# A change to a kernel

A Trainium2 kernel in raw Bass. Each change is traced through the code before it is run; then its result is given, and at the end why.

## The inputs

From the reference program:

~~~python
D_MODEL = 1024
BATCH = 1
SEQ = 1024
DEPTH = 2
N_MEM = 256
EPS = 1e-6
CHUNK = 64
CONV_W = 4
GLA_HEADS = 4
GLA_DK = 64
GLA_DV = 128
GLA_KEY = GLA_HEADS * GLA_DK
GLA_VAL = GLA_HEADS * GLA_DV
GLA_GATE_RANK = 16
GLA_GATE_NORM = 16.0
LRU_WIDTH = D_MODEL // 2
LRU_BLOCKS = 4
LRU_BLOCK = LRU_WIDTH // LRU_BLOCKS
LRU_C = 8.0
AB_IN = 2 * GLA_KEY + 2 * GLA_VAL + GLA_GATE_RANK + 2 * LRU_WIDTH
AB_MIX = GLA_VAL + LRU_WIDTH
GDN_HEADS = 8
GDN_DK = 128
GDN_DV = 128
GDN_KEY = GDN_HEADS * GDN_DK
GDN_VAL = GDN_HEADS * GDN_DV
GDN_CONV_CH = 2 * GDN_KEY + GDN_VAL
GDN_IN = GDN_CONV_CH + GDN_VAL + 2 * GDN_HEADS
XA_HEADS = 4
XA_DH = D_MODEL // XA_HEADS
D_FF = 4 * D_MODEL
N_EVEN = (DEPTH + 1) // 2
N_ODD = DEPTH // 2
kernel_name = "hybrid_gla_rglru_gdn_memxattn_block"
F32 = jnp.float32
~~~

The reference program's inputs, by name, type and shape:

~~~text
x: float32 [1, 1024, 1024]
mem: float32 [1, 256, 1024]
mix_pre_g: float32 [2, 1024]
mix_post_g: float32 [2, 1024]
ab_w_in: float32 [1, 1024, 2576]
gla_gk_w2: float32 [1, 16, 256]
gla_gk_b: float32 [1, 256]
gla_norm_g: float32 [1, 128]
lru_conv_w: float32 [1, 4, 512]
lru_conv_b: float32 [1, 512]
lru_w_a: float32 [1, 4, 128, 128]
lru_b_a: float32 [1, 512]
lru_w_x: float32 [1, 4, 128, 128]
lru_b_x: float32 [1, 512]
lru_lambda: float32 [1, 512]
ab_w_out: float32 [1, 1024, 1024]
gdn_w_in: float32 [1, 1024, 4112]
gdn_conv_w: float32 [1, 4, 3072]
gdn_a_log: float32 [1, 8]
gdn_dt_bias: float32 [1, 8]
gdn_norm_g: float32 [1, 128]
gdn_w_out: float32 [1, 1024, 1024]
xa_pre_g: float32 [2, 1024]
xa_mem_g: float32 [2, 1024]
xa_post_g: float32 [2, 1024]
xa_w_q: float32 [2, 1024, 1024]
xa_w_kv: float32 [2, 1024, 2048]
xa_w_o: float32 [2, 1024, 1024]
mlp_pre_g: float32 [2, 1024]
mlp_post_g: float32 [2, 1024]
mlp_w1: float32 [2, 1024, 4096]
mlp_w2: float32 [2, 4096, 1024]
~~~

## The kernel

This version passes the check below. Parts that the changes do not touch are left out, as marked.

~~~python
from contextlib import ExitStack
import concourse.bass as bass
from concourse import mybir
F32 = mybir.dt.float32
F32R = mybir.dt.float32r
U8 = mybir.dt.uint8
ALU = mybir.AluOpType
ACT = mybir.ActivationFunctionType
AX_X = mybir.AxisListType.X
ds = bass.ds
P = 128
D = 1024
SEQ = 1024
KT = D // P
HALF = 512
N_MEM = 256
CH = 128
NCH = SEQ // CH
LEVELS = 7
EPS = 1e-6
GLA_H, GLA_DK = 4, 64
LRU_T = 4
# ... lines 23 to 27 left out
MLP_G, MLP_T = 8, 4
# ... lines 29 to 33 left out
N_COL = sum(k for _, k in VECTORS)
# ... lines 35 to 37 left out
        self.sem, self.names, self.next = sem, names.split(), 0
    def credit(self, eng):
        self.eng = eng
        eng.sem_inc(self.sem, self.AHEAD * len(self.names))
    def at(self, name, i=0):
        return (i + self.AHEAD) * len(self.names) + (self.names.index(name) + 1)
    def done(self, ins, name, i=None):
        assert self.names[self.next] == name, (self.names[self.next], name)
        self.next = (self.next + 1) % len(self.names)
        ins.then_inc(self.sem, 1)
        if i is not None:
            self.eng.wait_ge(self.sem, self.at(name, i))
class Chain:
    def __init__(self, eng, sem):
        self.eng, self.sem, self.base, self.k = eng, sem, 0, 0
# ... lines 53 to 56 left out
    def loop(self, n, per, body):
        base, self.k = self.base + self.k, 0
        with self.eng.Fori(0, n) as i:
            self.base = i * per + base if per else base
            body(i)
            assert self.k == per, (self.k, per)
        self.base, self.k = base + n * per, 0
class Plan:
    def __init__(self):
        self.banks, self.need = [], []
        self.slot, self.prev, self.nth, self.after, self.lag = [], [], [], [], []
        self.at, self.by_hand = {}, set()
        self.ring, self.last, self.held, self.count = 0, {}, {}, {}
    def unit(self, width=1):
        if width == 2:
            self.ring += self.ring % 2
        banks = tuple((self.ring + k) % 4 for k in range(width))
        self.ring += width
        self.need.append(max(self.last.get(b, -1) for b in banks))
        for b in banks:
# ... lines 77 to 82 stand in the diff
        self.prev.append(self.held.get(slot))
        self.held[slot] = n
        self.count[slot] = self.count.get(slot, 0) + 1
        self.nth.append(self.count[slot])
        self.after.append(None)
        self.lag.append(lag)
        return n
    def splits(self, u):
        return [n for n, p in enumerate(self.prev)
                if p is not None and self.after[p] + self.lag[p] == u and n not in self.by_hand]
def schedule():
    plan = Plan()
    def here(name):
        plan.at[name] = (len(plan.slot), len(plan.banks))
    def full(name, slots, extra=0):
        here(name)
        for s in slots:
            n = plan.block(s)
            plan.after[n] = plan.unit(2)
        for _ in range(extra):
            plan.unit(2)
    def group(name, slots):
        here(name)
        blocks = [plan.block(s) for s in slots]
        for _ in range(2):
# ... lines 108 to 114 stand in the diff
            group("mix1", (0, 1, 2, 3))
            full("mix1b", [n % 4 for n in range(4, 33)])
        group(f"out{layer}", ring)
        plan.by_hand.update(range(len(plan.slot) - 4, len(plan.slot)))
        here(f"kv{layer}")
# ... lines 120 to 124 left out
        for g in range(MLP_G):
            group(f"mlp{layer}.{g}", ring)
            here(f"mlp{layer}.{g}b")
            blocks = [plan.block(s, lag=1 if k == 3 else 2) for k, s in enumerate(ring)]
# ... lines 129 to 133 left out
def build(nc, xT, memT, wstream, lru_w, gk_w2, pvec_in, consts_in, masks_in, outT):
    plan = schedule()
    NB = len(plan.slot)
    base = (nc.sbuf_base + 63) // 64 * 64
    with ExitStack() as ctx:
        def place(name, offset, shape, dt):
            return nc.alloc_sbuf_tensor_at(name, shape, dt, offset=base + offset)
        def sem(name):
            return ctx.enter_context(nc.semaphore(name))
        UNIT = SEQ * 4
        WORK = 130880
# ... lines 145 to 148 left out
        whi = [place(f"whi{s}", at, [P, D], F32R) for s, at in enumerate(at_slot)]
        wraw = [place(f"wraw{s}", at + UNIT, [P, D], F32) for s, at in enumerate(at_slot)]
        wlo = [place(f"wlo{s}", at + UNIT, [P, D], F32R) for s, at in enumerate(at_slot)]
        consts = place("consts", 122880, [P, 3 * P], F32)
        masks = place("masks", 124416, [P, 2 * LEVELS + 2, P], U8)
        pvec = place("pvec", 126464, [P, N_COL + 2], F32)
        small = place("small", 127520, [P, 320], F32)
        sq = place("sq", 128800, [P, HALF], F32)
        work = place("work", WORK, [P, 20, SEQ], F32)
# ... lines 158 to 160 left out
        ps = ctx.enter_context(nc.psum_tensor("ps", [P, 8, HALF], F32))
        qkvz = nc.dram_tensor("qkvz", [4, GDN_H, P, SEQ], F32, kind="Internal").ap()
        ident, ones, tri = consts[:, 0:P], consts[:, P:2 * P], consts[:, 2 * P:3 * P]
        one_col, eps_col = pvec[:, N_COL:N_COL + 1], pvec[:, N_COL + 1:N_COL + 2]
        DIAG, COMPACT, CAUSAL = LEVELS, LEVELS + 1, 2 * LEVELS + 1
        def flat(ap):
            return ap.rearrange("p a n -> p (a n)")
        def unit(t, n=1):
            return flat(work[:, t:t + n, :])
# ... lines 170 to 177 left out
        def bank(b, n=1):
            return flat(ps[:, b:b + n, :])
        def out_of(u):
            return bank(plan.banks[u][0], len(plan.banks[u]))
        E = [slice(e * HALF, (e + 1) * HALF) for e in range(2)]
        def uh(t, e):
            return unit(t)[:, E[e]]
# ... lines 185 to 188 left out
        def col(name, k=0):
            return pvec[:, ds(k + COL[name], 1)]
# ... lines 191 to 194 left out
        SQ, SSQ, RSTD = 16, 18, 19
        w_in = [sem(f"w_in{s}") for s in range(4)]
        w_hi = sem("w_hi")
        w_split = sem("w_split")
        unit_done = sem("unit_done")
        evac = sem("evac")
# ... lines 201 to 214 left out
        xa_s, xa_t, xa_v, xa_max, xa_exp, xa_norm, xa_pt, xa_o = (
            sem(f"xa_{k}") for k in ("scores", "transposed", "weighted", "max", "exp", "norm", "pt", "out"))
        hid_hi, hid_ready = sem("hid_hi"), sem("hid_ready")
        gate_ready = sem("gate_ready")
        lru_conv, lru_lam, lru_in = sem("lru_conv"), sem("lru_lam"), sem("lru_in")
# ... lines 220 to 231 stand in the diff
        stored = [sem("stored0"), sem("stored1")]
        loaded = [[sem(f"loaded_{k}{g}") for k in "qkvz"] for g in range(2)]
# ... lines 234 to 238 left out
        ppe = [Steps(sem(f"gdn_prep_pe{g}"), "kt qt grow g vt z qk " + " ".join(f"q{n} t{n} x{n}" for n in inv))
               for g in range(2)]
        fpe = [Steps(sem(f"gdn_fin_pe{g}"), "ks vn su o") for g in range(2)]
        ope = [Steps(sem(f"gdn_out_pe{g}"), "ot") for g in range(2)]
        pact = [Steps(sem(f"gdn_prep_act{g}"), "kc eg E rk gt sq " + " ".join(f"q{n} t{n}" for n in inv) + " zd")
                for g in range(2)]
        fact = [Steps(sem(f"gdn_fin_act{g}"), "vn osq") for g in range(2)]
        oact = [Steps(sem(f"gdn_out_act{g}"), "ro hi") for g in range(2)]
        ppool = [Steps(sem(f"gdn_prep_pool{g}"), "LT qg kd") for g in range(2)]
        pdve = [Steps(sem(f"gdn_prep_dve{g}"), "m sc mn vb z at " + " ".join(f"z{n}" for n in inv)) for g in range(2)]
        fdve = [Steps(sem(f"gdn_fin_dve{g}"), "r st sv s ss") for g in range(2)]
        odve = [Steps(sem(f"gdn_out_dve{g}"), "o2 res lo") for g in range(2)]
        out_done = sem("out_done")
        HEADS = [(0, 0), (1, 0), (0, 1), (1, 1), (2, 0), (3, 0), (2, 1), (3, 1)]
        READY = {"mix0": 0, "out0": KT, "xq0": 2 * KT, "xo0": 4 * KT, "mlp0": 5 * KT, "mix1": 7 * KT, "xq1": 9 * KT,
                 "xo1": 11 * KT, "mlp1": 12 * KT}
        POST_A, POST_B, PRE_A, PRE_B = 2, 3, 4, 5
# ... lines 256 to 260 left out
        def in_lin(first, *shape):
            n = 1
            for k in shape:
                n *= k
            names = "abc"[:len(shape)]
            return lin[:, first:first + n].rearrange(f"p ({' '.join(names)}) -> p {' '.join(names)}",
                                                     **dict(zip(names, shape)))
# ... lines 268 to 282 stand in the diff
        def halves(ap, level):
            half = CH >> (level + 1)
            v = ap.rearrange("p h (n s t) -> p h n s t", s=2, t=half)
            return v[:, :, :, 0, :], v[:, :, :, 1, :]
        T64 = [(slice(64 * t, 64 * t + 64), slice(64 * t, 64 * t + 64)) for t in range(2)]
# ... lines 288 to 304 left out
        def gdn_slots(link, slot, per):
            slot(None, None, None, (0, 0))
            slot((0, 0), None, None, (1, 0))
            slot((1, 0), None, (0, 0), (0, 1))
            def body(i):
                slot((0, i + 1), (0, i), (1, i), (1, i + 1))
                slot((1, i + 1), (1, i), (0, i + 1), (0, i + 2))
# ... lines 312 to 327 stand in the diff
            def load(n, arrived=None):
                s = plan.slot[n]
                if plan.prev[n] is not None:
                    sp.wait_ge(unit_done, plan.after[plan.prev[n]] + 1)
# ... lines 332 to 335 left out
            for layer in range(2):
# ... lines 337 to 339 left out
                        sp.wait_ge(gpe.sem, gpe.at("tr", NCH - 1))
# ... lines 341 to 344 left out
                with sp.Fori(0, MLP_G - 1) as g:
                    for k in range(2 * MLP_T):
                        s = plan.slot[n1 + k]
                        sp.wait_ge(unit_done, per_u * g + (plan.after[plan.prev[n1 + k]] + 1))
# ... lines 349 to 351 left out
            for e in range(2):
                for t in range(KT):
                    sp.wait_ge(h_new, 80 + 8 * e + t + 1)
                    sp.dma_start(outT[:, t, E[e]], hh(t, e)).then_inc(out_done, 16)
# ... lines 356 to 381 stand in the diff
                pool.wait_ge(fpe[g].sem, fpe[g].at("o", p - 1))
                ppool[g].done(nc.gpsimd.tensor_tensor(un(18, g), un(4, g), un(0, g), ALU.mult), "qg")
                pool.wait_ge(pact[g].sem, pact[g].at("kc", p))
# ... lines 385 to 387 left out
            gpool.credit(pool)
            gprep.credit(pool)
            nc.gpsimd.memset(one_col, 1.0).then_inc(cols_set, 1)
# ... lines 391 to 401 stand in the diff
        @block.scalar
        def _(eng):
# ... lines 404 to 406 left out
            def met():
                eng.sem_inc(act_waits, 1)
# ... lines 409 to 414 left out
            def splits(u, arrived=0):
                for n in plan.splits(u):
                    if n >= count["split"]:
                        split_hi(n, arrived)
# ... lines 419 to 600 left out
                def body(g):
                    for k in range(24):
                        splits(u + k, 8 * MLP_T * g)
                        if k < 8:
                            hidden(u, k, h0 + 8, g, per)
# ... lines 606 to 631 left out
            def mixer0():
                ua, ub = plan.at["mix0a"][1], plan.at["mix0b"][1]
                R, I = (lambda t: lin[:, t * SEQ:(t + 1) * SEQ]), (lambda t: lin[:, (4 + t) * SEQ:(5 + t) * SEQ])
                def evacuate(u, out, func, **kw):
                    eng.wait_ge(unit_done, u + 1)
                    A(out, out_of(u), func, **kw).then_inc(evac, 1)
# ... lines 638 to 650 left out
                for hp in range(2):
# ... lines 652 to 658 left out
                    A(unit(18), unit(18), ACT.Ln, bias=one_col).then_inc(gk_log, 1)
                eng.wait_ge(lru_lam, 1)
                for t in range(LRU_T):
                    eng.wait_ge(lru_in, t + 1)
                    A(unit(t), R(t), ACT.Exp, scale=small[:, 300 + t:301 + t])
                    A(R(t), R(t), ACT.Tanh, scale=small[:, 304 + t:305 + t]).then_inc(lru_decay, 1)
                splits(ub + 1)
                splits(ub + 2)
                for t in range(LRU_T):
                    if t == 2:
# ... lines 669 to 718 stand in the diff
                    A(part(LRU_T + h, 0), unit(8 + h), ACT.Copy).then_inc(hi_ready, 1)
                split_hi(plan.at["out0"][0] + 3)
                eng.wait_ge(act_ready, 2 * KT)
            def mixer1():
# ... lines 723 to 730 left out
                def body(h, i=0):
# ... lines 732 to 777 left out
                    eng.wait_ge(pdve[g].sem, pdve[g].at("at", p - 1))
                    eng.wait_ge(ppool[g].sem, ppool[g].at("qg", p - 1))
                    eng.wait_ge(fpe[g].sem, fpe[g].at("ks", p - 1))
# ... lines 781 to 784 left out
                    eng.wait_ge(ppe[g].sem, ppe[g].at("kt", p))
# ... lines 786 to 888 left out
                output_squares(1, NCH - 1)
# ... lines 890 to 896 stand in the diff
            eng.dma_start(unit(10), lru_w).then_inc(lruw_in, 16)
            eng.dma_start(small[0:16, 0:256], gk_w2).then_inc(lruw_in, 16)
# ... lines 899 to 906 left out
            A(small[:, 284:288], small[:, 284:288], ACT.Exp, scale=-1.0).then_inc(lam_exp, 1)
# ... lines 908 to 916 left out
        def _(eng):
            V = nc.vector
            TT, TS, STT = V.tensor_tensor, V.tensor_scalar, V.scalar_tensor_tensor
            link = Chain(eng, dve_chain)
            count = {"sq": 0, "adds": 0, "normed": 0, "split": 0}
            def met():
                eng.sem_inc(dve_waits, 1)
# ... lines 924 to 929 left out
            def splits(u, before=0):
                for n in plan.splits(u):
                    if n >= count["split"]:
                        split_lo(n, before)
# ... lines 934 to 1083 left out
                def output(i):
                    h, e = HEADS[i]
                    eng.wait_ge(xa_v, k8 + i + 1)
                    V.tensor_copy(work[:, 2 * h:2 * h + 2, E[e]], ps[:, 6:8, :]).then_inc(xa_o, 1)
# ... lines 1088 to 1158 left out
                def scaled(u, k, g=0, per=0):
                    t, e = k % 4, k // 4
                    eng.wait_ge(unit_done, per * g + (u + k + 1))
                    STT(out=hidf[:, t, 1, E[e]], in0=out_of(u + k), scalar=0.0, in1=uh(RSTD, e), op0=ALU.max,
                        op1=ALU.mult).then_inc(evac, 1)
# ... lines 1164 to 1208 left out
                def body(g):
                    group(g, u, h0 + 8)
                    for k in range(16):
                        splits(u + 8 + k, 2 * MLP_T * g)
                        total(u, k, g, per)
# ... lines 1214 to 1243 left out
            def decay_rates():
# ... lines 1245 to 1250 left out
                TS(small[:, 304:308], small[:, 288:292], LRU_C, None, ALU.mult).then_inc(lru_lam, 1)
            def mixer0():
                ua = plan.at["mix0a"][1]
                R, I = (lambda t: lin[:, t * SEQ:(t + 1) * SEQ]), (lambda t: lin[:, (4 + t) * SEQ:(5 + t) * SEQ])
                normalised(1)
# ... lines 1256 to 1261 stand in the diff
                for t in range(LRU_T):
                    scaled(ua + t, unit(8 + t % 2))
                    eng.wait_ge(evac, ua + t + 1)
                    convolve(unit(8 + t % 2), unit(t), lambda k: col("lru_conv_w", 4 * t + k), col("lru_conv_b", t),
# ... lines 1266 to 1271 left out
                for t in range(LRU_T):
                    eng.wait_ge(evac, ua + 9 + 2 * t + 2)
# ... lines 1274 to 1285 left out
                def lru_gains(t):
                    eng.wait_ge(lru_decay, t + 1)
                    link(TT(unit(18), unit(t), unit(t), ALU.mult))
                    STT(out=R(t), in0=unit(18), scalar=1.0, in1=R(t), op0=ALU.add, op1=ALU.mult) \
                        .then_inc(lru_gain, 1)
                    eng.wait_ge(lru_gain, t + 1)
                def lru_scan(t):
                    eng.wait_ge(lru_root, t + 1)
                    link(TT(I(t), I(t), R(t), ALU.mult))
                    link(V.tensor_tensor_scan(R(t), unit(t), I(t), 0.0, ALU.mult, ALU.add))
# ... lines 1296 to 1348 stand in the diff
                    V.tensor_copy(part(t, 0), unit(t)).then_inc(hi_ready, 1)
                    eng.wait_ge(hi_ready, n0 + t + 1)
                    TT(part(t, 1), unit(t), part(t, 0).bitcast(F32), ALU.subtract).then_inc(act_ready, 1)
# ... lines 1352 to 1360 stand in the diff
                        .then_inc(act_ready, 1)
                split_lo(plan.at["out0"][0] + 3)
            def mixer1():
                u, u0 = plan.at["mix1"][1], plan.at["mix1b"][1]
                def fresh(k):
                    splits(u + k)
                    eng.wait_ge(unit_done, u + k + 1)
                    TT(uh((0, 1, 10, 8)[k % 4], k // 4), out_of(u + k), uh(RSTD, k // 4), ALU.mult).then_inc(evac, 1)
# ... lines 1369 to 1380 left out
                def scaled(u, out, i=0):
                    splits(u, 4 * i)
                    eng.wait_ge(unit_done, 4 * i + (u + 1))
                    TT(out, out_of(u), unit(RSTD), ALU.mult).then_inc(evac, 1)
                def body(h, i=0):
# ... lines 1386 to 1500 left out
                def state(g, c):
                    on_pe(fpe[g], "o", c)
                    for k in range(4):
                        s = hd(15, g)[:, k, :]
                        last = STT(out=s, in0=s, scalar=gs[g]["egs"][:, k:k + 1], in1=gb(g, 0)[:, k * P:(k + 1) * P],
                                   op0=ALU.mult, op1=ALU.add)
                    fdve[g].done(last, "s")
# ... lines 1508 to 1571 left out
                state(1, NCH - 1)
                output_squares(1, NCH - 1)
                result_lo(0, NCH - 1)
                output_scaled(1, NCH - 1)
# ... lines 1576 to 1582 stand in the diff
                split_lo(n)
            first_lo()
            eng.wait_ge(mask_in, 16)
            link(V.tensor_copy(masks[:], unit(14, 2).rearrange("p (m n) -> p m n", n=P)))
# ... lines 1587 to 1595 left out
        def _(eng):
            mm, tr = nc.tensor.matmul, nc.tensor.transpose
            link = Chain(eng, None)
            def met():
                eng.sem_inc(pe_waits, 1)
# ... lines 1601 to 1659 left out
            def transposes(out, src, n):
                for h in range(n):
                    last = tr(out[:, h, :], src[:, h, :], ident)
                return last
# ... lines 1664 to 1774 left out
            def mlp(layer):
# ... lines 1776 to 1795 left out
                def body(g):
                    up(n, u, g, per)
                    down(n + 4, u + 8, h0 + 8, g, per)
# ... lines 1799 to 1804 left out
            def mixer0():
# ... lines 1806 to 1811 left out
                for t in range(LRU_T):
                    eng.wait_ge(lru_conv, t + 1)
                    for k in range(2):
# ... lines 1815 to 1820 left out
                        last.then_inc(unit_done, 1)
                for hp in range(2):
                    u = ua + 9 + 2 * LRU_T + hp
                    eng.wait_ge(evac, plan.need[u] + 1)
                    for half in range(2):
                        at = slice(half * HALF, (half + 1) * HALF)
                        last = mm(out_of(u)[:, at], small[0:16, hp * P:(hp + 1) * P], unit(11)[0:16, at], start=True,
# ... lines 1828 to 1884 stand in the diff
                n0, u0 = plan.at["mix1b"]
                for k in range(3):
                    both_halves(n0 + k, u0 + k)
                eng.wait_ge(evac, u0 + 1)
                transposes(heads_of(bank(4, 2)), heads(7), NCH).then_inc(ba_t, 1)
# ... lines 1890 to 1892 left out
                mm(bank(6)[:, 0:64], tri, unit(9)[:, 512:576], start=True, stop=True).then_inc(ba_cum, 1)
# ... lines 1894 to 1899 left out
                K, R, M, AT, Z, S, VN, KD, QG = (heads(t) for t in (1, 9, 10, 11, 13, 15, 16, 17, 18))
# ... lines 1901 to 1908 left out
                def decays(g, p):
# ... lines 1910 to 1958 left out
                def output(g, c, first):
                    on(fdve[g], "s", c - 1)
                    for h in H[g][first:first + 2]:
                        o = gb(g, 3)[:, (h % 4) * P:(h % 4 + 1) * P]
                        mm(o, QG[:, h, :], S[:, h, :], start=True, stop=False)
                        last = mm(o, AT[:, h, :], VN[:, h, :], start=False, stop=True)
                    if first:
                        fpe[g].done(last, "o")
# ... lines 1967 to 2063 left out
                units([(n + 3, u + 3)], 0)
                for g in range(2):
# ... lines 2066 to 2072 stand in the diff
            for layer in range(2):
                if layer:
# ... lines 2075 to 2078 left out
def host_arrays(x):
    import numpy as np
    def block(w):
        full = np.zeros((D, P), w.dtype)
        full[:, :w.shape[1]] = w
        return full.reshape(KT, P, P).transpose(1, 0, 2).reshape(P, D)
    def blocks(w):
        return [block(w[:, n:n + P]) for n in range(0, w.shape[1], P)]
    def vector(v):
# ... lines 2088 to 2094 stand in the diff
        if layer:
            w = x["gdn_w_in"][0]
# ... lines 2097 to 2106 left out
        for g in range(MLP_G):
            rows = slice(g * MLP_T * P, (g + 1) * MLP_T * P)
# ... lines 2109 to 2120 left out
    for level in range(LEVELS):
# ... lines 2122 to 2128 left out
    masks = np.stack(levels + [np.eye(P, dtype=bool)] + compact + [levels[-1].T, tok[:, None] <= tok[None, :]], axis=1)
# ... lines 2130 to 2147 left out
~~~

## The check

Each version is built for the chip and then run in the instruction-level simulator with its race detector on. The run must end, and the outputs must be finite and agree with the reference within bounds. A version can fail by a data race, a semaphore race, a deadlock, NaN or inf, wrong values, a read of memory that it has not written, or a refusal by the build. The simulator fills memory that was never written with NaN and refuses most reads of bytes that still belong to an earlier tile.

## Change 1, to the kernel above

~~~diff
--- before.py
+++ after.py
@@ -77,6 +77,11 @@
             self.last[b] = len(self.banks)
         self.banks.append(banks)
         return len(self.banks) - 1
+    def fixed(self, bank):
+        self.need.append(self.last.get(bank, -1))
+        self.last[bank] = len(self.banks)
+        self.banks.append((bank,))
+        return len(self.banks) - 1
     def block(self, slot, lag=1):
         n = len(self.slot)
         self.slot.append(slot)
@@ -108,7 +113,12 @@
             for n in blocks:
                 plan.after[n] = plan.unit()
     full("mix0a", [n % 3 for n in range(9)], extra=2 * LRU_T + 2)
-    full("mix0b", [n % 3 for n in range(9, 21)])
+    full("mix0b", [n % 3 for n in range(9, 17)])
+    here("mix0g")
+    for k in range(17, 21):
+        n = plan.block(k % 3)
+        for _ in range(2):
+            plan.after[n] = plan.fixed(7)
     for layer in range(2):
         ring = (1, 2, 0, 3) if layer else (0, 1, 2, 3)
         if layer:
@@ -220,12 +230,16 @@
         lam_exp, lru_decay, lru_gain, lru_root, lru_y = (sem("lam_exp"), sem("lru_decay"), sem("lru_gain"),
                                                          sem("lru_root"), sem("lru_y"))
         gk_log, gk_part, gk_cum = sem("gk_log"), sem("gk_part"), sem("gk_cum")
-        gprep = Steps(sem("gla_prep"), "sub")
-        gpool = Steps(sem("gla_pool"), "E")
-        gsel = Steps(sem("gla_select"), "m0 L0 m1 L1 m2 L2 m3 L3 S")
-        gexp = Steps(sem("gla_exp"), "exp stage")
-        gev = Steps(sem("gla_evac"), "tr o")
-        gpe = Steps(sem("gla_pe"), "tr L0 L1 L2 L3 o s")
+        gprep = Steps(sem("gla_prep"), "a b")
+        gpool = Steps(sem("gla_pool"), "a b")
+        gexp = Steps(sem("gla_exp"), "a b")
+        gsel = Steps(sem("gla_select"), "q L0 L1 L2 L3")
+        gstate = Steps(sem("gla_state"), "S")
+        gev = Steps(sem("gla_evac"), "tr")
+        gout = Steps(sem("gla_out"), "o")
+        gpe = Steps(sem("gla_pe"), "L0 L1 L2 tr L3")
+        gfin = Steps(sem("gla_fin_pe"), "o s")
+        sig_ready, sig_done = sem("sig_ready"), sem("sig_done")
         o_sq, o_stat, o_ln, o_rstd, o_n = (sem(f"o_{k}") for k in ("sq", "stat", "ln", "rstd", "n"))
         conv_done, silu_done = sem("conv_done"), sem("silu_done")
         z_used = sem("z_used")
@@ -268,15 +282,13 @@
         W2, W4 = 2 * CH, 4 * CH
         gla = {
             "E": [in_lin(j * 9 * W2, 9, 2, CH) for j in range(2)],
-            "QZ": [in_lin(18 * W2 + j * W4, 4, CH) for j in range(2)],
-            "AT": in_lin(18 * W2 + 2 * W4, 4, CH),
-            "ktok": in_lin(18 * W2 + 3 * W4, 2, CH),
-            "vtok": in_lin(19 * W2 + 3 * W4, 4, CH),
-            "S": in_lin(19 * W2 + 4 * W4, 2, P),
-            "VS": [in_lin(20 * W2 + (4 + j) * W4, 4, CH) for j in range(2)],
-            "KS": [unit(18)[:, j * W2:(j + 1) * W2].rearrange("p (h n) -> p h n", h=2) for j in range(2)],
-            "QS": [unit(18)[:, (2 + j) * W2:(3 + j) * W2].rearrange("p (h n) -> p h n", h=2) for j in range(2)],
-            "decay": [small[:, 308 + 2 * j:310 + 2 * j].unsqueeze(2) for j in range(2)],
+            "QE": [in_lin(18 * W2 + j * W2, 2, CH) for j in range(2)],
+            "AT": [in_lin(20 * W2 + j * W4, 4, CH) for j in range(2)],
+            "ktok": in_lin(20 * W2 + 2 * W4, 2, CH),
+            "vtok": in_lin(21 * W2 + 2 * W4, 4, CH),
+            "S": in_lin(21 * W2 + 3 * W4, 2, P),
+            "sig": unit(18)[:, 0:HALF],
+            "decay": [small[:, 308 + 2 * j:310 + 2 * j].unsqueeze(2) for j in range(4)],
         }
         gs = [{name: small[:, 192 + 48 * g + 4 * k:196 + 48 * g + 4 * k] for k, name in
                enumerate(("rk", "sq", "g", "bt", "brk", "egt", "nb", "nbeg", "egs", "oss", "ro", "eq"))} for g in range(2)]
@@ -312,16 +324,6 @@
             link.loop(NCH - 2, per, body)
             slot((0, NCH - 1), (0, NCH - 2), (1, NCH - 2), (1, NCH - 1))
             slot((1, NCH - 1), (1, NCH - 2), (0, NCH - 1), None)
-        def chunks(link, prepare, finish, per):
-            prepare(0, 0)
-            def body(i):
-                for j in range(2):
-                    prepare(2 * i + (j + 1), 1 - j)
-                    finish(2 * i + j, j)
-            link.loop(NCH // 2 - 1, per, body)
-            prepare(NCH - 1, 1)
-            finish(NCH - 2, 0)
-            finish(NCH - 1, 1)
         block = ctx.enter_context(nc.Block())
         @block.sync
         def _(sp):
@@ -356,26 +358,33 @@
             sp.wait_ge(out_done, 16 * 2 * KT)
         @block.gpsimd
         def _(pool):
-            def gla_prepare(c, j):
+            def gla_decays(c):
                 tt = nc.gpsimd.tensor_tensor
-                e, b = gla["E"][j], work[:, 16:18, ds(c * CH, CH)]
-                pool.wait_ge(gpe.sem, gpe.at("o", c - 2))
+                e, b = gla["E"][c % 2], work[:, 16:18, c * CH:(c + 1) * CH]
+                pool.wait_ge(gpe.sem, gpe.at("L3", c - 2))
                 for level in range(LEVELS):
                     b_lo, b_up = halves(b, level)
                     e_lo, e_up = halves(e[:, level], level)
                     ref = b_lo[:, :, :, b_lo.shape[3] - 1:b_lo.shape[3]].to_broadcast(list(b_lo.shape))
                     tt(e_lo, ref, b_lo, ALU.subtract)
-                    tt(e_up, b_up, ref, ALU.subtract)
-                gprep.done(tt(e[:, 7], b[:, :, CH - 1:CH].to_broadcast([P, 2, CH]), b, ALU.subtract), "sub")
-                q, k = (work[:, t:t + 2, ds(c * CH, CH)] for t in (4, 6))
-                pool.wait_ge(gexp.sem, gexp.at("exp", c))
-                if isinstance(c, int):
-                    pool.wait_ge(evac, plan.at["mix0b"][1] + 12)
+                    last = tt(e_up, b_up, ref, ALU.subtract)
+                    if level == 3:
+                        gprep.done(last, "a")
+                gprep.done(tt(e[:, 7], b[:, :, CH - 1:CH].to_broadcast([P, 2, CH]), b, ALU.subtract), "b")
+            def gla_operands(c):
+                tt = nc.gpsimd.tensor_tensor
+                e = gla["E"][c % 2]
+                q, k = (work[:, t:t + 2, c * CH:(c + 1) * CH] for t in (12, 14))
+                pool.wait_ge(gexp.sem, gexp.at("a", c))
                 for level in range(LEVELS):
+                    if level == 4:
+                        pool.wait_ge(gexp.sem, gexp.at("b", c))
                     e_lo, e_up = halves(e[:, level], level)
                     tt(e_lo, e_lo, halves(k, level)[0], ALU.mult)
-                    tt(e_up, e_up, halves(q, level)[1], ALU.mult)
-                gpool.done(tt(e[:, 7], e[:, 7], k, ALU.mult), "E")
+                    last = tt(e_up, e_up, halves(q, level)[1], ALU.mult)
+                    if level == 3:
+                        gpool.done(last, "a")
+                gpool.done(tt(e[:, 7], e[:, 7], k, ALU.mult), "b")
             def gdn(p, g):
                 pool.wait_ge(pact[g].sem, pact[g].at("E", p))
                 ppool[g].done(nc.gpsimd.tensor_tensor(hd(5, g), hd(6, g), every(tri, 4), ALU.mult), "LT")
@@ -391,11 +400,14 @@
             nc.gpsimd.memset(eps_col, EPS).then_inc(cols_set, 1)
             pool.wait_ge(gk_cum, 2 * NCH)
             pool.wait_ge(lru_y, LRU_T)
-            for j in range(2):
-                gla_prepare(j, j)
-            with pool.Fori(1, NCH // 2) as i:
-                for j in range(2):
-                    gla_prepare(2 * i + j, j)
+            gla_decays(0)
+            pool.wait_ge(evac, plan.at["mix0b"][1] + 4)
+            for c in range(NCH):
+                if c + 1 < NCH and c < 1:
+                    gla_decays(c + 1)
+                gla_operands(c)
+                if 1 <= c < NCH - 1:
+                    gla_decays(c + 1)
             with pool.Fori(0, NCH) as p:
                 for g in range(2):
                     gdn(p, g)
@@ -669,50 +681,64 @@
                         splits(ub + 3)
                     eng.wait_ge(lru_gain, t + 1)
                     A(R(t), R(t), ACT.Sqrt).then_inc(lru_root, 1)
-                for t in range(GLA_H):
-                    splits(ub + 4 + t)
-                    eng.wait_ge(evac, ub + 4 + t + 1)
-                    A(unit(12 + t), unit(12 + t), ACT.Silu).then_inc(gate_ready, 1)
-                splits(ub + 8)
-                splits(ub + 9)
+                splits(ub + 4)
+                splits(ub + 5)
                 nc.scalar.preload_act_table_set("natural_log_exp_and_others")
                 eng.wait_ge(lru_y, LRU_T)
-                def prepare(c, j):
-                    e, vs, ks = gla["E"][j], gla["VS"][j], gla["KS"][j]
-                    eng.wait_ge(gpe.sem, gpe.at("L3", c - 2))
-                    eng.wait_ge(gprep.sem, gprep.at("sub", c))
-                    eng.wait_ge(gsel.sem, gsel.at("S", c - 2))
-                    A(e[:, 0:8], e[:, 0:8], ACT.Exp)
-                    A(e[:, 8], work[:, 16:18, ds(c * CH, CH)], ACT.Exp)
-                    gexp.done(A(gla["decay"][j], work[:, 16:18, ds(c * CH + (CH - 1), 1)], ACT.Exp), "exp", c)
-                    if isinstance(c, int) and c == 0:
-                        eng.wait_ge(evac, ub + 12)
-                    met()
-                    A(vs, work[:, 8:12, ds(c * CH, CH)], ACT.Copy)
-                    A(gla["QS"][j], work[:, 4:6, ds(c * CH, CH)], ACT.Copy)
-                    gexp.done(A(ks, work[:, 6:8, ds(c * CH, CH)], ACT.Copy), "stage", c)
-                def finish(c, j):
+                ug = plan.at["mix0g"][1]
+                def decays(c):
+                    e, at = gla["E"][c % 2], slice(c * CH, (c + 1) * CH)
+                    eng.wait_ge(gprep.sem, gprep.at("a", c))
+                    gexp.done(A(e[:, 0:4], e[:, 0:4], ACT.Exp), "a")
+                    eng.wait_ge(gsel.sem, gsel.at("q", c - 2))
+                    A(e[:, 8], work[:, 16:18, at], ACT.Exp)
+                    A(gla["decay"][c % 4], work[:, 16:18, (c + 1) * CH - 1:(c + 1) * CH], ACT.Exp)
+                    eng.wait_ge(gprep.sem, gprep.at("b", c))
+                    gexp.done(A(e[:, 4:8], e[:, 4:8], ACT.Exp), "b")
+                def token_major(c):
                     eng.wait_ge(gpe.sem, gpe.at("tr", c))
                     A(gla["ktok"], bank(5)[:, 0:2 * P].rearrange("p (h n) -> p h n", h=2), ACT.Copy)
-                    gev.done(A(gla["vtok"], bank(4).rearrange("p (h n) -> p h n", h=4), ACT.Copy), "tr", c)
-                    eng.wait_ge(gpe.sem, gpe.at("o", c))
-                    met()
-                    gev.done(A(work[:, 8:12, ds(c * CH, CH)], bank(6).rearrange("p (h n) -> p h n", h=4), ACT.Copy),
-                             "o", c)
-                chunks(link, prepare, finish, 0)
+                    gev.done(A(gla["vtok"], bank(4).rearrange("p (h n) -> p h n", h=4), ACT.Copy), "tr")
+                def output(c):
+                    eng.wait_ge(gfin.sem, gfin.at("o", c))
+                    gout.done(A(work[:, 8:12, c * CH:(c + 1) * CH], bank(6).rearrange("p (h n) -> p h n", h=4), ACT.Copy),
+                              "o")
+                def gate(c):
+                    t, e = c // 2, c % 2
+                    eng.wait_ge(evac, ug + c + 1)
+                    eng.wait_ge(sig_done, c)
+                    link(A(gla["sig"], uh(4 + t, e), ACT.Exp, scale=-1.0))
+                    link(A(gla["sig"], gla["sig"], ACT.Ln, bias=one_col))
+                    A(gla["sig"], gla["sig"], ACT.Exp, scale=-1.0).then_inc(sig_ready, 1)
+                decays(0)
+                splits(ub + 6)
+                decays(1)
+                splits(ub + 7)
+                splits(ub + 8)
+                for c in range(NCH + 1):
+                    if c:
+                        output(c - 1)
+                    if c < NCH:
+                        token_major(c)
+                    if c:
+                        gate(c - 1)
+                        if c < NCH:
+                            splits(ug + c)
+                    if c + 2 < NCH:
+                        decays(c + 2)
                 for n in range(3):
                     split_hi(plan.at["out0"][0] + n)
-                eng.wait_ge(gsel.sem, gsel.at("S", NCH - 1))
+                eng.wait_ge(gstate.sem, gstate.at("S", NCH - 1))
                 eng.dma_start(hres[:], xT).then_inc(x_in, 16)
-                eng.wait_ge(gev.sem, gev.at("o", NCH - 1))
+                eng.wait_ge(gout.sem, gout.at("o", NCH - 1))
                 for h in range(GLA_H):
-                    A(unit(4 + h), unit(8 + h), ACT.Square).then_inc(o_sq, 1)
+                    A(unit(12 + h), unit(8 + h), ACT.Square).then_inc(o_sq, 1)
                 for h in range(GLA_H):
                     eng.wait_ge(o_stat, h + 1)
-                    A(unit(4 + h), bank(4 + 2 * (h % 2), 2), ACT.Ln, scale=1.0 / P, bias=eps_col).then_inc(o_ln, 1)
+                    A(unit(12 + h), bank(4 + 2 * (h % 2), 2), ACT.Ln, scale=1.0 / P, bias=eps_col).then_inc(o_ln, 1)
                 eng.wait_ge(o_ln, GLA_H)
                 for h in range(GLA_H):
-                    A(unit(4 + h), unit(4 + h), ACT.Exp, scale=-0.5).then_inc(o_rstd, 1)
+                    A(unit(12 + h), unit(12 + h), ACT.Exp, scale=-0.5).then_inc(o_rstd, 1)
                 eng.wait_ge(act_ready, KT + LRU_T)
                 for h in range(GLA_H):
                     eng.wait_ge(o_n, h + 1)
@@ -890,7 +916,7 @@
                 output_rms(1, NCH - 1)
                 result_hi(1, NCH - 1)
                 split_hi(plan.at["out1"][0] + 3)
-            for s in (gexp, gev, *pact, *fact, *oact):
+            for s in (gexp, gev, gout, *pact, *fact, *oact):
                 s.credit(eng)
             for t in range(KT):
                 eng.dma_start(hres[:, t, :], xT[:, t, :]).then_inc(x_tile_in[t], 16)
@@ -1256,6 +1282,8 @@
                 ub = plan.at["mix0b"][1]
                 def scaled(u, out, factor=1.0):
                     splits(u)
+                    evacuate(u, out, factor)
+                def evacuate(u, out, factor=1.0):
                     eng.wait_ge(unit_done, u + 1)
                     STT(out=out, in0=out_of(u), scalar=factor, in1=unit(RSTD), op0=ALU.mult, op1=ALU.mult) \
                         .then_inc(evac, 1)
@@ -1296,53 +1324,79 @@
                     eng.wait_ge(gate_ready, t + 1)
                     TT(unit(t), R(t), unit(4 + t), ALU.mult).then_inc(lru_y, 1)
                 eng.wait_ge(evac, ub)
-                scaled(ub, unit(8))
+                scaled(ub, unit(12), float(GLA_DK) ** -0.5)
                 gla_gate(0)
-                scaled(ub + 1, unit(9))
+                scaled(ub + 1, unit(13), float(GLA_DK) ** -0.5)
                 gla_gate(1)
+                for t in (0, 1):
+                    scaled(ub + 2 + t, unit(14 + t))
+                    lru_gains(2 * t)
+                    lru_gains(2 * t + 1)
+                for t in (0, 1):
+                    scaled(ub + 4 + t, unit(8 + t))
+                    lru_scan(2 * t)
+                    lru_scan(2 * t + 1)
+                eng.wait_ge(lru_y, LRU_T)
+                for buf in (*gla["AT"], gla["S"]):
+                    link(V.memset(buf, 0.0))
                 for t in (2, 3):
-                    scaled(ub + t, unit(8 + t))
-                    lru_gains(2 * t - 4)
-                    lru_gains(2 * t - 3)
-                for t in range(GLA_H):
-                    scaled(ub + 4 + t, unit(12 + t))
-                    lru_scan(t)
-                eng.wait_ge(lru_y, LRU_T)
-                for buf in (*gla["QZ"], gla["AT"], gla["S"]):
-                    link(V.memset(buf, 0.0))
-                for t in range(2):
-                    scaled(ub + 8 + t, unit(4 + t), float(GLA_DK) ** -0.5)
-                for t in range(2):
-                    scaled(ub + 10 + t, unit(6 + t))
+                    evacuate(ub + 4 + t, unit(8 + t))
+                splits(ub + 6)
+                splits(ub + 7)
+                splits(ub + 8)
                 eng.wait_ge(gk_cum, 2 * NCH)
-                eng.wait_ge(evac, ub + 12)
+                eng.wait_ge(evac, ub + 8)
                 n0 = KT
-                def finish(c, j):
-                    at4 = gla["AT"].rearrange("p (a b) n -> p a b n", a=2)
-                    qz = gla["QZ"][j].rearrange("p (h r) n -> p h r n", r=2)
-                    eng.wait_ge(gexp.sem, gexp.at("exp", c))
-                    for par in range(2):
-                        rows = slice(64 * par, 64 * par + 64)
-                        TT(qz[rows, :, par, :], gla["E"][j][rows, 8], work[rows, 4:6, ds(c * CH, CH)], ALU.mult)
-                    eng.wait_ge(gpe.sem, gpe.at("o", c - 1))
-                    for pair in range(4):
-                        eng.wait_ge(gpe.sem, gpe.at(f"L{pair}", c))
-                        met()
-                        for lv in range(2):
-                            mask = masks[:, 2 * pair + lv, :].unsqueeze(1).unsqueeze(1).to_broadcast([P, 2, 2, CH])
-                            data = ps[:, 2 * (pair % 2):2 * (pair % 2) + 2, lv * W2:(lv + 1) * W2] \
-                                .rearrange("p a (b n) -> p a b n", b=2)
-                            gsel.done(V.copy_predicated(at4, mask, data), f"L{pair}" if lv else f"m{pair}", c)
-                            if not lv:
-                                met()
-                    eng.wait_ge(gpe.sem, gpe.at("s", c))
-                    eng.wait_ge(gsel.sem, gsel.at("S", c - 1))
+                ug = plan.at["mix0g"][1]
+                def decayed_queries(c):
+                    eng.wait_ge(gexp.sem, gexp.at("b", c))
+                    eng.wait_ge(gfin.sem, gfin.at("o", c - 2))
+                    gsel.done(TT(gla["QE"][c % 2], gla["E"][c % 2][:, 8], work[:, 12:14, c * CH:(c + 1) * CH], ALU.mult),
+                              "q")
+                def select(c, pair):
+                    at4 = gla["AT"][c % 2].rearrange("p (a b) n -> p a b n", a=2)
+                    eng.wait_ge(gpe.sem, gpe.at(f"L{pair}", c))
+                    for lv in range(2):
+                        mask = masks[:, 2 * pair + lv, :].unsqueeze(1).unsqueeze(1).to_broadcast([P, 2, 2, CH])
+                        data = ps[:, 2 * (pair % 2):2 * (pair % 2) + 2, lv * W2:(lv + 1) * W2] \
+                            .rearrange("p a (b n) -> p a b n", b=2)
+                        copy = V.copy_predicated(at4, mask, data)
+                        if not lv:
+                            link(copy)
+                    gsel.done(copy, f"L{pair}", c)
+                def state(c):
+                    eng.wait_ge(gfin.sem, gfin.at("s", c))
                     for hp in range(2):
                         s = gla["S"][:, hp, :]
-                        last = STT(out=s, in0=s, scalar=gla["decay"][j][:, hp, :], in1=bank(7)[:, hp * P:(hp + 1) * P],
-                                   op0=ALU.mult, op1=ALU.add)
-                    gsel.done(last, "S", c)
-                link.loop(NCH // 2, 0, lambda i: [finish(2 * i + j, j) for j in range(2)])
+                        last = STT(out=s, in0=s, scalar=gla["decay"][c % 4][:, hp, :],
+                                   in1=bank(5)[:, W2 + hp * P:W2 + (hp + 1) * P], op0=ALU.mult, op1=ALU.add)
+                    gstate.done(last, "S")
+                def gate(c):
+                    t, e = c // 2, c % 2
+                    eng.wait_ge(unit_done, ug + c + 1)
+                    TT(uh(4 + t, e), bank(7), uh(RSTD, e), ALU.mult).then_inc(evac, 1)
+                def gated(c):
+                    t, e = c // 2, c % 2
+                    eng.wait_ge(sig_ready, c + 1)
+                    TT(uh(4 + t, e), uh(4 + t, e), gla["sig"], ALU.mult).then_inc(sig_done, 1)
+                for c in range(NCH + 1):
+                    if c < NCH:
+                        decayed_queries(c)
+                        select(c, 0)
+                    if c:
+                        gate(c - 1)
+                    if c < NCH:
+                        select(c, 1)
+                    if c:
+                        state(c - 1)
+                        if c < NCH:
+                            splits(ug + c)
+                    if c < NCH:
+                        select(c, 2)
+                    if c:
+                        gated(c - 1)
+                    if c < NCH:
+                        select(c, 3)
                 for n in range(3):
                     split_lo(plan.at["out0"][0] + n)
                 for t in range(LRU_T):
@@ -1352,9 +1406,9 @@
                 for h in range(GLA_H):
                     eng.wait_ge(o_rstd, h + 1)
                     o = unit(8 + h)
-                    link(STT(out=o, in0=o, scalar=col("gla_norm_g"), in1=unit(4 + h), op0=ALU.mult, op1=ALU.mult))
-                    eng.wait_ge(gate_ready, LRU_T + h + 1)
-                    TT(o, o, unit(12 + h), ALU.mult).then_inc(o_n, 1)
+                    link(STT(out=o, in0=o, scalar=col("gla_norm_g"), in1=unit(12 + h), op0=ALU.mult, op1=ALU.mult))
+                    eng.wait_ge(sig_done, 2 * h + 2)
+                    TT(o, o, unit(4 + h), ALU.mult).then_inc(o_n, 1)
                 for h in range(GLA_H):
                     eng.wait_ge(hi_ready, n0 + LRU_T + h + 1)
                     TT(part(LRU_T + h, 1), unit(8 + h), part(LRU_T + h, 0).bitcast(F32), ALU.subtract) \
@@ -1576,7 +1630,7 @@
                 result(1, NCH - 1)
                 result_lo(1, NCH - 1)
                 split_lo(plan.at["out1"][0] + 3)
-            for s in (gsel, *pdve, *fdve, *odve):
+            for s in (gsel, gstate, *pdve, *fdve, *odve):
                 s.credit(eng)
             eng.wait_ge(const_in, 32)
             for n in range(3):
@@ -1828,57 +1882,86 @@
                                   stop=True)
                     last.then_inc(unit_done, 1)
                 nb, ub = plan.at["mix0b"]
-                for k in range(12):
+                for k in range(8):
                     both_halves(nb + k, ub + k)
-                def chunk(c, j):
-                    e, ks, q = gla["E"][j], gla["KS"][j], gla["QS"][j]
-                    eng.wait_ge(gpool.sem, gpool.at("E", c))
-                    eng.wait_ge(gexp.sem, gexp.at("stage", c))
+                ng, ug = plan.at["mix0g"]
+                eng.wait_ge(evac, ub + 8)
+                def pair(c, p):
+                    e, at = gla["E"][c % 2], slice(c * CH, (c + 1) * CH)
+                    if p == 0:
+                        eng.wait_ge(gpool.sem, gpool.at("a", c))
+                        eng.wait_ge(gexp.sem, gexp.at("b", c))
+                    if p == 2:
+                        eng.wait_ge(gpool.sem, gpool.at("b", c))
+                    eng.wait_ge(gsel.sem, gsel.at(f"L{(p + 2) % 4}", c if p >= 2 else c - 1))
+                    for lv in range(2):
+                        level = 2 * p + lv
+                        for h in range(GLA_H):
+                            par, hp = h % 2, h // 2
+                            rows = slice(64 * par, 64 * par + 64)
+                            lhs = e[rows, level, hp, :] if level < DIAG else work[rows, 14 + hp, at]
+                            rhs = e[rows, level, hp, :] if level < DIAG else work[rows, 12 + hp, at]
+                            to = lv * W2 + hp * CH
+                            last = mm(ps[:, 2 * (p % 2) + par, to:to + CH], lhs, rhs, start=True, stop=True)
+                    gpe.done(last, f"L{p}")
+                def token_major(c):
                     eng.wait_ge(gev.sem, gev.at("tr", c - 1))
-                    transposes(bank(4).rearrange("p (h n) -> p h n", h=4), gla["VS"][j], 4)
-                    gpe.done(transposes(bank(5)[:, 0:W2].rearrange("p (h n) -> p h n", h=2), e[:, 7], 2), "tr")
-                    for pair in range(4):
-                        if pair < 2:
-                            eng.wait_ge(gsel.sem, gsel.at(f"L{pair + 2}", c - 1))
-                        else:
-                            eng.wait_ge(gsel.sem, gsel.at(f"L{pair - 2}", c))
-                        for lv in range(2):
-                            level = 2 * pair + lv
-                            for h in range(GLA_H):
-                                par, hp = h % 2, h // 2
-                                rows = slice(64 * par, 64 * par + 64)
-                                lhs = e[rows, level, hp, :] if level < DIAG else ks[rows, hp, :]
-                                rhs = e[rows, level, hp, :] if level < DIAG else q[rows, hp, :]
-                                at = lv * W2 + hp * CH
-                                last = mm(ps[:, 2 * (pair % 2) + par, at:at + CH], lhs, rhs, start=True, stop=True)
-                        gpe.done(last, f"L{pair}")
+                    eng.wait_ge(gstate.sem, gstate.at("S", c - 1))
+                    transposes(bank(5)[:, 0:W2].rearrange("p (h n) -> p h n", h=2), gla["E"][c % 2][:, 7], 2)
+                    gpe.done(transposes(bank(4).rearrange("p (h n) -> p h n", h=4),
+                                        work[:, 8:12, c * CH:(c + 1) * CH], 4), "tr")
+                def output(c):
                     eng.wait_ge(gev.sem, gev.at("tr", c))
-                    eng.wait_ge(gsel.sem, gsel.at("S", c - 1))
+                    eng.wait_ge(gstate.sem, gstate.at("S", c - 1))
                     eng.wait_ge(gsel.sem, gsel.at("L3", c))
+                    eng.wait_ge(gout.sem, gout.at("o", c - 1))
                     for h in range(GLA_H):
                         par, hp = h % 2, h // 2
+                        rows = slice(64 * par, 64 * par + 64)
                         o = bank(6)[:, h * CH:(h + 1) * CH]
-                        mm(o, gla["S"][:, hp, :], gla["QZ"][j][:, h, :], start=True, stop=False)
-                        last = mm(o, gla["vtok"][:, h, :], gla["AT"][:, 2 * par + hp, :], start=False, stop=True)
-                    gpe.done(last, "o")
+                        mm(o, gla["S"][rows, hp, :], gla["QE"][c % 2][rows, hp, :], start=True, stop=False)
+                        last = mm(o, gla["vtok"][:, h, :], gla["AT"][c % 2][:, 2 * par + hp, :], start=False, stop=True)
+                    gfin.done(last, "o")
                     for h in range(GLA_H):
                         par, hp = h % 2, h // 2
-                        last = mm(ps[64 * par:64 * par + 64, 7, hp * P:(hp + 1) * P],
+                        last = mm(ps[64 * par:64 * par + 64, 5, W2 + hp * P:W2 + (hp + 1) * P],
                                   gla["ktok"][:, hp, 64 * par:64 * par + 64], gla["vtok"][:, h, :], start=True,
                                   stop=True)
-                    gpe.done(last, "s")
-                def body(i):
-                    for j in range(2):
-                        chunk(2 * i + j, j)
-                link.loop(NCH // 2, 0, body)
-                eng.wait_ge(gsel.sem, gsel.at("S", NCH - 1))
+                    gfin.done(last, "s")
+                def gate(c, kts):
+                    n, u = ng + c // 2, ug + c
+                    s = plan.slot[n]
+                    if kts[0] == 0:
+                        eng.wait_ge(w_split, n + 1)
+                        if c:
+                            eng.wait_ge(evac, plan.need[u] + 1)
+                    for kt in kts:
+                        for hl, xp in ((0, 0), (0, 1), (1, 0)):
+                            last = mm(out_of(u), (wlo if hl else whi)[s][:, kt * P:(kt + 1) * P], act[:, kt, xp, E[c % 2]],
+                                      start=kt == hl == xp == 0, stop=kt == KT - 1 and hl == 1)
+                    if kts[-1] == KT - 1:
+                        last.then_inc(unit_done, 1)
+                for c in range(NCH + 1):
+                    if c < NCH:
+                        pair(c, 0)
+                        pair(c, 1)
+                        gate(c, (0, 1))
+                    if c:
+                        output(c - 1)
+                    if c < NCH:
+                        pair(c, 2)
+                        gate(c, (2, 3))
+                        token_major(c)
+                        pair(c, 3)
+                        gate(c, (4, 5, 6, 7))
+                eng.wait_ge(gstate.sem, gstate.at("S", NCH - 1))
                 for h in range(GLA_H):
                     eng.wait_ge(o_sq, h + 1)
                     if h >= 2:
                         eng.wait_ge(o_ln, h - 1)
                     for half in range(2):
                         at = slice(half * HALF, (half + 1) * HALF)
-                        last = mm(bank(4 + 2 * (h % 2), 2)[:, at], ones, unit(4 + h)[:, at], start=True, stop=True)
+                        last = mm(bank(4 + 2 * (h % 2), 2)[:, at], ones, unit(12 + h)[:, at], start=True, stop=True)
                     last.then_inc(o_stat, 1)
             def mixer1():
                 first_half("mix1", 2, [None, {3: lambda: stat(2, PRE_B)}])
@@ -2066,7 +2149,7 @@
                     on(odve[g], "lo", NCH - 1)
                 for k in range(4):
                     units([(n + k, u + 4 + k)], 1, after={3: lambda: mem_stat_(1)} if k == 0 else None)
-            for s in (gpe, *ppe, *fpe, *ope):
+            for s in (gpe, gfin, *ppe, *fpe, *ope):
                 s.credit(eng)
             eng.wait_ge(const_in, 32)
             mixer0()
@@ -2088,7 +2171,7 @@
         return v.reshape(-1, P).T
     w_in, stream = x["ab_w_in"][0], []
     q, k, v, g, lr, lx, lg = np.split(w_in, [256, 512, 1024, 1536, 1552, 2064], axis=1)
-    stream += blocks(lx) + blocks(lg) + blocks(lr) + blocks(v) + blocks(g) + blocks(q) + blocks(k)
+    stream += blocks(lx) + blocks(lg) + blocks(lr) + blocks(q) + blocks(k) + blocks(v) + blocks(g)
     out0 = x["ab_w_out"][0]
     outs = [np.concatenate([out0[512:], out0[:512]]), x["gdn_w_out"][0]]
     for layer in range(2):
~~~

### Trace

1. Hunks in order.
- `fixed(7)` adds one-bank units. `mix0b` shrinks to blocks 9..16, and `mix0g` takes blocks 17..20 with two bank-7 units each.
- Semaphores: `gprep/gpool/gexp` become "a b", `gsel` "q L0..L3", `gpe` "L0 L1 L2 tr L3". `gstate`, `gout`, `gfin`, `sig_ready` and `sig_done` are new.
- Buffers: `QZ/VS/KS/QS` go. `QE`, two `AT`, `sig` in unit 18 and four `decay` in `small` 308..315 come. `chunks` is removed.
- Pool is split into `gla_decays` and `gla_operands`, now static. Scalar gets `decays, token_major, output, gate`. Vector gets interleaved `select, state, gate, gated`.
- q is in units 12-13, k in 14-15, v in 8-11, the gate in 4-7. PE interleaves the gate projection. Credits and the host stream order follow.

2. Does the host order match? lx 4, lg 4, lr 1 make blocks 0..8. q2, k2, v4 are 9..16 and g4 is 17..20. Vector evacuates ub, ub+1 to 12, 13 with the 1/8 scale, ub+2, ub+3 to 14, 15, and ub+4..7 to 8..11. They agree.

3. Plan numbers: ua=0, ub=19, ug=27. A block n is split at `after[n-3]+1`: 12..16 at ub+1..ub+5, 17 at ub+6, 18 at ub+7, 19 at ub+8, 20 (prev 17, after ug+1) at ug+2. Scalar calls ub+1..ub+8, then `splits(ug + c)` for c=1..7. Vector does the same, its last three after `evacuate`. Both reach block 20 at c=2. The ring advances by 16 instead of 24, both multiples of 4, so later banks keep their numbers.

4. Does `Steps.done` assert? The gpe order per chunk is L0, L1, L2, tr, L3, which matches `pair 0,1,2, token_major, pair 3`. gsel is q, L0..L3. gfin is o, s. gprep and gpool are a, b, and Scalar's gexp is a, b. Every object is credited by its producer. The `c-2` waits need AHEAD of at least 2; that line is left out, but the old code also used `c - 2`.

5. lin layout in floats: E 0..4608, QE 4608..5120, AT 5120..6144, ktok ..6400, vtok ..6912, S ..7168, below 8192. No overlap. `small` ends at 320; whether 312..315 has another user is in left-out lines.

6. E buffer reuse: `gla_decays(c)` waits `L3` of c-2. PE's tr (reads level 7) precedes L3, and matmuls complete in order. Level 8 is rewritten by Scalar after `gsel.at("q", c - 2)`, its only reader. `decay[c%4]`: `decays(c+4)` runs after `output(c+1)`, whose PE work waited `S` of c. All closed.

7. Bank 5 now holds ktok transposes and the state product. Can Scalar read it while PE writes "s"? `output(c)` waits `gev.at("tr", c)`. Can transposes meet Vector's read? `token_major` waits `gstate.at("S", c - 1)`. Both pairs are ordered, and Scalar's next read follows the transpose.

8. Banks 0-3: `pair(c,p)` waits L2/L3 of c-1 or L0/L1 of c. The first use follows `evac, ub + 8`. Bank 6 is guarded by `gout`. Bank 7: c=0 has no evac wait, but `pair(0,0)` has waited gpool a, hence gk_cum and lru_y. From c=1, need is the prior gate unit. Its accumulation spans other matmuls, none in bank 7, so its written-bits survive.

9. Output matmuls: `mm(o, gla["S"][rows...], QE[rows...])` uses 64 rows at 0 or 64 in one bank, where the old QZ used all 128. The Trainium skill's PSUM page says row tiles must not write one bank at once. Between par 0 and par 1 stands `mm(o, vtok, AT)` over all 128 rows, sharing row groups with both. Two different half-height tiles are therefore never adjacent. Values: S partitions 64*par hold that head's keys, so the sum equals the zero-padded form. Each start clears the bank's bits only after the previous head has finished.

10. AT double buffer: Vector's `select(c+2,0)` waits L0 of c+2, issued after PE's `output(c)`. Both halves are zeroed, and the masks cover the same elements each time. The two copies within a pair are separated by `link`, the next pair by `gsel.done(..., c)`.

11. Deadlock, c=0: Pool does decays 0, waits evac ub+4, decays 1, operands 0. Scalar does decays 0 and 1 and the splits. Vector's lo splits wait for these, and lru_y is already given. Pool's decays 2 waits L3 of 0, which needs no select past select(0,1).
Trip c=2: PE pairs 0 and 1, then gate(2) needs w_split 19 (done) and evac ug+2, given by Vector after select(2,0). output(1) needs gev tr 1 and L3 of 1. Vector's state(1), then its split of block 20, waits for Scalar. Scalar needs output(1), tr 2 and evac ug+2. tr 2 needs L0 of 2 and S 1, both before that split. No cycle.
Trip c=8: output(7), gate(7), state(7), gated(7) run without new pairs.

12. Sigmoid: Scalar's `gate(c)` waits `evac, ug+c+1` and `sig_done, c`. Vector overwrites the gate half after `sig_ready`. The maths is g·exp(-ln(1+exp(-g))), the SiLU. Exp and Ln share the preloaded set. Old users of unit 18 precede lru_y or gk_cum.

13. Early write of units 12-15: the masks staged in 14-15 were copied at the start under `link`. Scratch in `gla_gate` is left out, so no claim is made on it. Units 4-7 are rewritten after lru_y. v chunks are transposed before `output` overwrites them.

14. Tail: the hres DMA waits S 7, after PE's last lin reads. Squares into 12-15 follow gout 7, after L3 of 7. Stat banks 6-7 follow Scalar's wait for evac ug+8. act is overwritten by Vector only after unit_done ug+8. The sync wait on `tr` of 7 still exists by name. By then pair 2 of chunk 7 has waited gpool b and pair 0 gexp b, so units 16-17 are dead.

15. No fault was found. The riskiest access is the 64-row matmul into bank 6, closed by the full-height matmul between the halves. Next is bank 5 sharing, closed by the `gev` and `gstate` waits. The forecast is a pass, with residual doubt in the unseen users of `small` 312..315 and units 12-13.

Verdict before the run: it passes the check (chance of passing: 77 in 100).

### Result

The version failed with a data race.

~~~text
PsumBankConflict: PSUM bank conflict (core 0): PE WRITE(ps) and the earlier PE WRITE(ps) both use PSUM bank 6, partitions 0-31, and nothing orders them: the earlier instruction is PE instruction #923 and engine PE is only synchronized with PE instructions through #908. PSUM collision: two Tensor Engine matmuls from different row tiles (stationary operands at SBUF partitions 0 and 64, tiling mode 64x128) write the same PSUM bank quadrant (partitions 0-127 and 0-127) without ordering. The PE array runs different row tiles of one tiling mode concurrently; on trn2 this is NRT error 1004 (PSUM_COLLISION) at 4 or more fp32 columns per matmul and silently wrong sums at 1-2 columns.
Prior Instruction I-8286 :  PE Matmult wait:S[gla_out]>=2 out=[dt.float32@ps_set+3072:[[4096, 128], [1, 128]]] in=[dt.float32@lin_50_set+4608:[[8192, 64], [1, 128]], dt.float32@lin_50_set+6912:[[8192, 64], [1, 128]]] start_tensor_calc=True stop_tensor_calc=False tile_size=(64, 128) tile_position=(0, 0) 
Current Instruction I-8288 :  PE Matmult out=[dt.float32@ps_set+3200:[[4096, 128], [1, 128]]] in=[dt.float32@lin_50_set+528896:[[8192, 64], [1, 128]], dt.float32@lin_50_set+531200:[[8192, 64], [1, 128]]] start_tensor_calc=True stop_tensor_calc=False tile_size=(64, 128) tile_position=(64, 0) 
~~~

## Trying a fix

The message names two PE matmuls into bank 6 in mode 64x128: I-8286 at tile_position (0, 0), `ps_set+3072`, and I-8288 at (64, 0), `ps_set+3200`. They are the `gla["S"][rows, hp, :]` products of heads 0 and 1 in `output(0)`. The change replaced the full-height `QZ` operand with `rows` slices. Step 9 saw this pair but took the full-height `vtok` matmul between them as order. To the detector it is none: PE is synchronized only through #908, and the earlier write is #923. A repair must complete the row-0 heads before the row-64 heads start. Taking heads 0, 2, 1, 3 leaves one crossing per chunk, which a `gfin` step can close; across chunks the `gout` wait already serves. `pair` gives each `par` its own bank, so it needs nothing.

~~~diff
--- before.py
+++ after.py
@@ -239,5 +239,5 @@
         gout = Steps(sem("gla_out"), "o")
         gpe = Steps(sem("gla_pe"), "L0 L1 L2 tr L3")
-        gfin = Steps(sem("gla_fin_pe"), "o s")
+        gfin = Steps(sem("gla_fin_pe"), "e o s")
         sig_ready, sig_done = sem("sig_ready"), sem("sig_done")
         o_sq, o_stat, o_ln, o_rstd, o_n = (sem(f"o_{k}") for k in ("sq", "stat", "ln", "rstd", "n"))
@@ -1916,5 +1916,5 @@
                     eng.wait_ge(gsel.sem, gsel.at("L3", c))
                     eng.wait_ge(gout.sem, gout.at("o", c - 1))
-                    for h in range(GLA_H):
+                    for h in (0, 2, 1, 3):
                         par, hp = h % 2, h // 2
                         rows = slice(64 * par, 64 * par + 64)
@@ -1922,4 +1922,6 @@
                         mm(o, gla["S"][rows, hp, :], gla["QE"][c % 2][rows, hp, :], start=True, stop=False)
                         last = mm(o, gla["vtok"][:, h, :], gla["AT"][c % 2][:, 2 * par + hp, :], start=False, stop=True)
+                        if h == 2:
+                            gfin.done(last, "e", c)
                     gfin.done(last, "o")
                     for h in range(GLA_H):
~~~

The new `e` increment sits on head 2's last matmul, and PE waits for it before head 1, so both row-0 writes are complete. With AHEAD 2 the credit is 6 and `e` of chunk c counts 3c + 7, exactly what the wait asks; `o` and `s` shift through `at`. PE waits only on its own issued work, so no cycle arises. Head columns and sums stay. The risk left is a fault hidden behind this first stop, such as unseen scratch in units 12-13. Chance of passing: 83 in 100.

The patched version passed the check.

The run confirms that the reordering with the `e` wait satisfies the check; it tested neither part alone, and the patched version was not run on a chip. It cures the fault. It gives up issuing head 1's products before head 2's last matmul has completed. The cause's "A repair must complete the row-0 heads" is too strong: full-height operands, as `QZ` was, or separate banks would also serve. No other printed place needs it.

## Why change 1 failed

The deciding rule is in the message and in the Trainium skill's PSUM page: different row tiles of one tiling mode must not write one bank and quadrant at the same time, and software must order them. Before the change the zero-padded `QZ` made these products full height, so bank 6 met no row tiles. The run does not show whether a chip would be harmed with a full-height matmul in between.

The trace in hindsight. Step 9 found the right instructions and the right rule, then closed with "Two different half-height tiles are therefore never adjacent". The rule asks for order, and `output` had no wait inside its head loop.

The printed code held a warning: `pair` sends its 64-row matmuls to `ps[:, 2 * (p % 2) + par, ...]`, a separate bank for each row half.

Step 15 repeated the mistake, calling the access closed "by the full-height matmul between the halves". Step 9's value argument does hold, and the patched version keeps those 64-row operands.

To carry over. When a change gives matmuls operands of fewer rows, as the 64-row slices here, check that different row tiles of one tiling mode (here those starting at SBUF partitions 0 and 64) do not write the same PSUM bank and quadrant without a wait for the earlier write's completion or an explicit drain between them. Do not count another PE matmul standing between them as that ordering.
